# A change to a kernel

A Trainium2 kernel in raw Bass. Each change is traced through the code before it is run; then its result is given, and at the end why.

## The inputs

From the reference program:

~~~python
D_MODEL = 2048
BATCH = 1
SEQ = 256
DEPTH = 2
CHUNK = 64
N_A = DEPTH // 2
N_B = DEPTH - N_A
CONV_WIDTH = 31
SB_HEADS = 16
SB_HEAD_DIM = D_MODEL // SB_HEADS
Q_BLOCK = 128
PEER_HEADS = 8
N_KEYS = 128
N_EXPERTS = N_KEYS * N_KEYS
PEER_TOPK = 16
D_QUERY = 256
D_QHALF = D_QUERY // 2
TOKEN_BLOCK = 128
ALPHA = (2.0 * DEPTH) ** 0.25
DEEPNORM_BETA = (8.0 * DEPTH) ** -0.25
LN_EPS = 1e-5
kernel_name = "yoco_conformer_stickbreaking_peer"
_drawn_inputs = setup_inputs
def setup_inputs(seed: int = 0) -> dict:
    key = jax.random.key(seed)
    ks = jax.random.split(key, 20)
    D = D_MODEL
    f32 = jnp.float32
    nrm = lambda k, shape, scale: jax.random.normal(k, shape, f32) * scale
    return {
        "x": jax.random.normal(ks[0], (BATCH, SEQ, D), f32),
        "conv_w_in": nrm(ks[1], (N_A, D, 2 * D), D ** -0.5),
        "conv_b_in": nrm(ks[2], (N_A, 2 * D), 0.02),
        "conv_w_dw": nrm(ks[3], (N_A, CONV_WIDTH, 1, D), CONV_WIDTH ** -0.5),
        "conv_b_dw": nrm(ks[4], (N_A, D), 0.02),
        "conv_ln_g": 1.0 + nrm(ks[5], (N_A, D), 0.02),
        "conv_ln_b": nrm(ks[6], (N_A, D), 0.02),
        "conv_w_out": nrm(ks[7], (N_A, D, D), D ** -0.5 * DEEPNORM_BETA),
        "conv_b_out": nrm(ks[8], (N_A, D), 0.02),
        "attn_w_kv": jnp.concatenate([
            nrm(ks[9], (D, D), D ** -0.5),
            nrm(ks[10], (D, D), D ** -0.5 * DEEPNORM_BETA)], axis=1),
        "attn_w_q": nrm(ks[11], (N_B, D, D), D ** -0.5),
        "attn_w_o": nrm(ks[12], (N_B, D, D), D ** -0.5 * DEEPNORM_BETA),
        "peer_w_q": nrm(ks[13], (DEPTH, D, PEER_HEADS * D_QUERY), D ** -0.5),
        "peer_sub_keys": nrm(ks[14], (DEPTH, PEER_HEADS, 2, N_KEYS, D_QHALF), D_QHALF ** -0.5),
        "peer_u": nrm(ks[15], (DEPTH, N_EXPERTS, D), D ** -0.5),
        "peer_v": nrm(ks[16], (DEPTH, N_EXPERTS, D), DEEPNORM_BETA),
        "ln_g": 1.0 + nrm(ks[17], (DEPTH, 2, D), 0.02),
        "ln_b": nrm(ks[18], (DEPTH, 2, D), 0.02),
    }
def setup_inputs(seed=0):
    import zlib
    import numpy as np
    out = dict(_drawn_inputs(seed))
    spreads = {}
    factors = {}
    for name, (base, spread) in spreads.items():
        noise = np.random.default_rng([zlib.crc32(name.encode()), seed]).standard_normal(out[name].shape)
        drawn = base * np.exp(spread * noise) if base else spread * noise
        out[name] = __import__('jax').numpy.asarray(drawn.astype(out[name].dtype))
    for name, factor in factors.items():
        out[name] = (out[name] * factor).astype(out[name].dtype)
    return out
~~~

## The kernel

This version passes the check below. Parts that the changes do not touch are left out, as marked.

~~~python
from contextlib import ExitStack
import concourse.bass as bass
from concourse import mybir
F32 = mybir.dt.float32
F32R = mybir.dt.float32r
U32 = mybir.dt.uint32
F8 = mybir.dt.float8e4
ALU = mybir.AluOpType
ACT = mybir.ActivationFunctionType
AX_X = mybir.AxisListType.X
P = 128
LN_EPS = 1e-5
TOPK = 16
RING = 4
# ... lines 15 to 23 left out
LAST = 6
DOUBLE = 2
OPEN_TILES = 2
LN_STEPS = 13
LN_HEAD = 9
HEAD_STEPS = 31
PART_LOGITS = 1
# ... lines 31 to 37 stand in the diff
    _, S, D = x.shape
    KC = D // P
    TB = S // P
    W = conv_w_dw.shape[1]
    PAD = W - 1
    HEADS = D // P
    LAYERS, PH, _, NKEY, DQ = peer_sub_keys.shape
# ... lines 45 to 50 left out
    HALF = D // 2
# ... lines 52 to 64 left out
    Q = D // 512
    PANELS = 8
    assert TB == 2 and KC == 16 and Q == 4 and NKEY == P and DQ == P and HC == KC
    P_OUT, P_WQ = 2 * PANELS, [3 * PANELS, 8 * PANELS]
    P_K, P_V, P_Q, P_O = 4 * PANELS, 5 * PANELS, 6 * PANELS, 7 * PANELS
    HALVES = 2 * PANELS
# ... lines 71 to 74 left out
    U_OUT, U_WQ = first_half(P_OUT), [first_half(n) for n in P_WQ]
    U_K, U_V, U_Q, U_O = first_half(P_K), first_half(P_V), first_half(P_Q), first_half(P_O)
    TOKEN_MAJOR = (range(U_OUT, U_OUT + HALVES), range(U_V, U_V + HALVES), range(U_O, U_O + HALVES))
    with ExitStack() as ctx:
        def sb(name, shape, dt=F32):
            return ctx.enter_context(nc.sbuf_tensor(name, shape, dt))
        def sem(name):
            return ctx.enter_context(nc.semaphore(name))
        ps = ctx.enter_context(nc.psum_tensor("ps", [P, 8, 512], F32))
        x_tok = sb("x_tok", [P, TB, D])
        ln_rows_at = nc.sbuf_base
        ln_rows = sb("ln_rows", [P, 2, D])
# ... lines 87 to 117 left out
        x_hi = nc.alloc_sbuf_tensor_at("x_hi", [P, KC, S], F32R, offset=x_chan_at)
        x_lo = nc.alloc_sbuf_tensor_at("x_lo", [P, KC, S], F32R, offset=work_at + 4 * 12288)
        conv_lo = nc.alloc_sbuf_tensor_at("conv_lo", [P, KC, S], F32R, offset=work_at + 4 * 4096)
        o_hi = nc.alloc_sbuf_tensor_at("o_hi", [P, KC, S], F32R, offset=work_at)
        o_lo = nc.alloc_sbuf_tensor_at("o_lo", [P, KC, S], F32R, offset=work_at + 4 * 8192)
        w_hi = nc.alloc_sbuf_tensor_at("w_hi", [P, 2, D], F32R, offset=ring_at + 4 * 2 * 2 * D)
        w_lo = nc.alloc_sbuf_tensor_at("w_lo", [P, 2, D], F32R, offset=ring_at + 4 * 3 * 2 * D)
# ... lines 125 to 130 left out
        more_add = nc.alloc_sbuf_tensor_at("more_add", [P, 2, HALF], F32, offset=x_chan_at + 4 * 2048)
        x_dot = nc.alloc_sbuf_tensor_at("x_dot", [P, KC, P], F32, offset=x_chan_at + 4 * 2048)
        last_v = nc.alloc_sbuf_tensor_at("last_v", [P, 2, HALF], F32, offset=x_chan_at)
        all_v = nc.alloc_sbuf_tensor_at("all_v", [P, D_RING, HALF], F32, offset=ln_rows_at)
# ... lines 135 to 144 left out
        conv = view(0, KC, S)
# ... lines 146 to 149 left out
        ch_rstd = view(9900, 2, S)
        pilot = view(12288 + 1200, S)
        ch_mean = view(12288 + 1500, S)
# ... lines 153 to 156 left out
        bias_row = view(11300, D)
# ... lines 158 to 170 left out
        sk_raw = view(16384, HC, P)
        sk_t = view(8704, HC, P)
        k_t = view(0, HEADS, S)
        v_tok = view(4096, TB, D)
        q_t = view(8192, HEADS, S)
        AW = S + P
# ... lines 177 to 183 stand in the diff
        open_row = [sem(f"open_row{i}") for i in range(OPEN_TILES)]
        g_row = [sem(f"g_row{i}") for i in range(G_RING)]
        v_all = [sem(f"v_all{i}") for i in range(D_RING)]
        v_last = [sem(f"v_last{i}") for i in range(D_RING)]
        vec_t, vec_taken = sem("vec_t"), sem("vec_taken")
        xt_ready, xt_taken = sem("xt_ready"), sem("xt_taken")
# ... lines 190 to 192 left out
        conv_split, o_split = sem("conv_split"), sem("o_split")
        w_rounded, w_split = sem("w_rounded"), sem("w_split")
        w_hi_used = sem("w_hi_used")
        proj = sem("proj")
# ... lines 197 to 202 left out
        ch_stat, ch_steps, ch_act = sem("ch_stat"), sem("ch_steps"), sem("ch_act")
# ... lines 204 to 236 left out
        def panel_chan(slot):
            return ring[:, slot, :].rearrange("p (c n) -> p c n", c=KC)
        def panel_tok(slot):
            return ring[:, slot, :].rearrange("p (c n) -> p c n", c=2)
        def landed(n):
            if n < P_OUT:
                return n // RING + 1
            return P_OUT // RING + (n - P_OUT) // 2 + 1
        def raw_half(u):
            slot, m = (u // 2) % 2, u % 2
            if any(u in r for r in TOKEN_MAJOR):
                return panel_tok(slot)[:, m, :]
            return panel_chan(slot)[:, :, m * P:(m + 1) * P]
        def half_as(buf, u):
            v = buf[:, u % 2, :]
            return v if any(u in r for r in TOKEN_MAJOR) else v.rearrange("p (c n) -> p c n", c=KC)
        def buffer_free(u):
            return max(IN_HALVES, IN_HALVES + u - 1)
        def u_tile(s):
            m = (s + U_RING - OPEN_TILES) % U_RING
            return ring[:, m // 2, (m % 2) * D:(m % 2 + 1) * D]
# ... lines 258 to 267 left out
        def add_tile(k):
            if k < 4:
                return work[:, 16384 + k * HALF:16384 + (k + 1) * HALF]
# ... lines 271 to 277 left out
        def last_row(k):
            if k < 2:
                return last_v[:, k, :]
            return work[:, (k - 2) * HALF:(k - 1) * HALF]
        def last_weight(j):
            return work[:, 2 * HALF + j * P:2 * HALF + (j + 1) * P]
        def dense_bank(tb, q):
            return Q * tb + q
        def coef_bank(tb):
            return (Q + 2) * tb
        def mix_bank(tb, b):
# ... lines 289 to 294 stand in the diff
            return (c + 2) * CHUNK_STEPS if c < KC // 2 else (KC // 2 + 2) * CHUNK_STEPS + (c - KC // 2) * (CHUNK_STEPS - 1)
        block = ctx.enter_context(nc.Block())
# ... lines 297 to 303 stand in the diff
                sp.dma_start(panel_chan(n % RING), by_columns(w)[:, :, col:col + 256]).then_inc(panel[n % RING], 16)
            def load_rows(n):
                if n and n % 2 == 0:
                    sp.wait_ge(ln_steps[n - 1], norm_at(n - 1, TB))
                for i, w in enumerate((ln_g, ln_b)):
                    sp.dma_start(ln_rows[:, i, :], w[n // 2, n % 2:n % 2 + 1, :].partition_broadcast(P)) \
                      .then_inc(rows_loaded, 16)
            def load_keys(layer):
# ... lines 312 to 318 stand in the diff
                sp.dma_start(vec_raw[at:at + KC, :], w.rearrange("l (r p) -> (l r) p", p=P)).then_inc(vec_loaded, 16)
            taps_by_row = conv_w_dw.rearrange("l w o (c p) -> (l w o c) p", p=P)
            RT = W * KC // 4
            sp.dma_start(taps_raw[0:RT, :, :], taps_by_row.rearrange("(r q) p -> q r p", q=RT)).then_inc(vec_loaded, 16)
            sp.dma_start(bias_row, conv_b_out[0:1, :].partition_broadcast(P)).then_inc(bias_loaded, 16)
            for n in range(RING // 2, RING):
                load_chan(w_in, n, (n % 2) * D + (n // 2) * 256)
            load_keys(0)
            with sp.Fori(1, 2 * PANELS // RING) as i:
                for s in range(RING):
                    sp.wait_ge(proj, 2 * RING * i + (2 * s - 2 * RING + (2 if s % 2 else 3)))
                    sp.dma_start(panel_chan(s), by_columns(w_in)[:, :, bass.ds(i * 512 + ((s % 2) * D + (s // 2) * 256), 256)]) \
                      .then_inc(panel[s], 16)
            def load_split(w, n, p, token_major=False, col=0):
                local = n - P_OUT
                if local < 2:
                    sp.wait_ge(proj, IN_HALVES - 5 + local)
                elif n >= P_K + 2 or n < P_K:
                    sp.wait_ge(w_split, 2 * (local - 1))
                if token_major:
                    to, src = panel_tok(local % 2), by_columns(w)[:, 2 * p:2 * p + 2, col:col + D]
                else:
                    to, src = panel_chan(local % 2), by_columns(w)[:, :, p * 256:p * 256 + 256]
                sp.dma_start(to, src).then_inc(panel[local % 2], 16)
# ... lines 343 to 348 left out
            def load_v(layer):
                rows = peer_v[layer]
                full = NKEY // D_RING - 1
                sp.wait_ge(u_used, (layer * TB * GROUPS + 1) * ND + 1)
                sp.wait_ge(u_turned, (layer * TB * GROUPS + 1) * 2 * NT + 2)
                for k in range(D_RING):
                    weighed = layer * ROUNDS * SETS // 2 + (k + 1) * (ROUNDS // D_RING) * SETS // 2
                    sp.wait_ge(set_weighed, weighed)
                    sp.wait_ge(set_weighed_pool, weighed)
                    sp.wait_ge(d_used, layer * NKEY + k + 1)
                    sp.dma_start(all_v[:, k, :], rows[k * P:(k + 1) * P, HALF:D]).then_inc(v_all[k], 16)
                with sp.Fori(1, full) as i:
                    for k in range(D_RING):
                        sp.wait_ge(d_used, i * D_RING + (layer * NKEY + k + 1))
                        sp.dma_start(all_v[:, k, :], rows[bass.ds(i * (D_RING * P) + k * P, P), HALF:D]).then_inc(v_all[k], 16)
                sp.wait_ge(mix_taken, 2 + BATCHES * TB * (layer + 1))
                for k in range(D_RING):
                    if k == 2:
                        sp.wait_ge(d_used, D_RING + layer * NKEY + 2 * HALF // P)
                    row = full * D_RING + k
                    sp.dma_start(last_row(k), rows[row * P:(row + 1) * P, HALF:D]).then_inc(v_last[k], 16)
                sp.wait_ge(d_used, D_RING + layer * NKEY + full * D_RING)
                load_rows(2 * layer + 1)
            load_v(0)
            sp.wait_ge(g_used, G_RING + ADDS - 1)
# ... lines 374 to 380 left out
            for p in range(PANELS):
                load_split(attn_w_o[0], P_O + p, p, True)
                if p == 2:
                    sp.wait_ge(o_split, HEADS)
# ... lines 385 to 388 left out
            for tb in range(TB):
                for half in range(2):
                    sp.wait_ge(ln_steps[3], row_done(3, tb, 2 * half + 1))
                    cols = slice(half * (D // 2), (half + 1) * (D // 2))
                    sp.dma_start(out[0, tb * P:(tb + 1) * P, cols], x_tok[:, tb, cols]).then_inc(stored, 16)
            sp.wait_ge(stored, 16 * TB * 2)
        @block.gpsimd
        def _(pool):
            pool.memset(ones[:, :], 1.0).then_inc(consts, 1)
            pool.memset(mean_ones, 1.0 / D).then_inc(consts, 1)
# ... lines 399 to 409 left out
            pool.tensor_scalar(alpha_ident[:, :], ident[:, :], ALPHA, None, ALU.mult).then_inc(consts, 1)
            def split_half(u):
                pool.wait_ge(w_rounded, u + 1)
                pool.wait_ge(proj, buffer_free(u))
                whole = u in TOKEN_MAJOR[0]
                for q in range(Q):
                    part = slice(q * 512, (q + 1) * 512) if whole else (slice(None), slice(q * Q, (q + 1) * Q))
                    last = pool.tensor_tensor(out=half_as(w_lo, u)[:, part] if whole else half_as(w_lo, u)[:, part[1], :],
                                              in0=raw_half(u)[:, part] if whole else raw_half(u)[:, part[1], :],
                                              in1=(half_as(w_hi, u)[:, part] if whole else half_as(w_hi, u)[:, part[1], :]).bitcast(F32),
                                              op=ALU.subtract)
                last.then_inc(w_split, 1)
            for layer in range(LAYERS):
                pool.wait_ge(w_split, U_WQ[layer])
                def copy_numbers(half, tb, slots, copies):
                    pool.tensor_copy(index_now[:, half, :], index[:, tb, slots]).then_inc(index_copied, 1)
                    pool.wait_ge(index_copied, copies)
                    pool.sem_inc(pool_tick, 1)
# ... lines 428 to 430 left out
                def gather_tile(half, s, turns, uses):
# ... lines 432 to 435 left out
                    pool.sem_inc(pool_tick, 1)
# ... lines 437 to 450 left out
                for u in range(HALVES):
# ... lines 452 to 457 left out
                    if u == HALVES - 2:
                        pool.wait_ge(w_split, U_WQ[layer] + HALVES - 2)
                        for s in range(2, 4):
                            issue(first_tile(s), 0, s, first_row(s))
                pool.wait_ge(w_split, U_WQ[layer] + HALVES)
                for s in range(4, 6):
                    issue(first_tile(s), 0, s, first_row(s))
                pool.wait_ge(proj, 2 * (P_WQ[layer] + PANELS))
# ... lines 466 to 490 left out
                for r in range(ROUNDS):
                    for m in range(SETS // 2, SETS):
                        n = r * SETS + m
                        pool.wait_ge(set_used, layer * ROUNDS * SETS + n + 1)
                        pool.tensor_tensor(out=hot_set[:, m, 0, :, :], in0=hot_8[:, n * PAIR:(n + 1) * PAIR, :],
                                           in1=by_slot[:, 1, 2, n * PAIR:(n + 1) * PAIR].unsqueeze(2).to_broadcast([P, PAIR, P]),
                                           op=ALU.mult).then_inc(set_weighed_pool, 1)
# ... lines 498 to 501 left out
                def gather_adds(half, first_slot, count, copies, n):
                    pool.tensor_copy(index_add[:, half, :, 0:count], index_v[:, :, first_slot]).then_inc(index_copied, 1)
                    pool.wait_ge(index_copied, copies)
                    pool.sem_inc(pool_tick, 1)
                    for k in range(TB * count):
                        pool.wait_ge(g_used, n + k)
                        pool.sem_inc(pool_tick, 1)
# ... lines 509 to 514 left out
                                    i * (2 * G_RING) + (layer * ADDS + half * G_RING + 1))
                for n in range(LOOP_ADDS, TILES):
                    gather_add(n)
                if layer == 0:
                    pool.wait_ge(d_used, D_RING + NKEY)
                    pool.wait_ge(w_split, U_K)
                    for u in range(2):
# ... lines 522 to 535 stand in the diff
                        for c in range(4):
                            mm = pe.transpose(ps[:, Q * tb + j, c * P:(c + 1) * P],
                                              x_tok[:, tb, (4 * j + c) * P:(4 * j + c + 1) * P], ident[:, :])
                        mm.then_inc(xt_ready, 1)
            def passes(k, u, hi, lo, cols, x_cols):
                for w, xx in ((w_hi, hi), (w_hi, lo), (w_lo, hi)):
                    yield half_as(w, u)[:, k, cols] if cols is not None else half_as(w, u), xx[:, k, x_cols]
            def multiply_chan(u, j, split_from=None):
                for k in range(KC):
                    if split_from is not None and k % 4 == 0:
                        pe.wait_ge(x_split, split_from + k // 4 + 1)
                    for t, (w, xx) in enumerate(passes(k, u, x_hi, x_lo, slice(0, P), slice(0, S))):
                        mm = pe.matmul(ps[:, j, 0:S], w, xx, start=(k == 0 and t == 0), stop=(k == KC - 1 and t == 2))
                mm.then_inc(proj, 1)
            def split_chan(u0, taken0, split_from):
                with pe.Fori(0, HALVES // 8) as i:
                    for j in range(8):
# ... lines 553 to 559 stand in the diff
                            mm.then_inc(bank_sum, 1)
                        if k == 0 and bank_free is not None:
                            bank_free(Q * tb + q)
                        for t, (w, xx) in enumerate(passes(k, u0 + k, hi, lo, None, slice(tb * P, (tb + 1) * P))):
                            mm = pe.matmul(ps[:, Q * tb + q, :], xx, w[:, q * 512:(q + 1) * 512],
# ... lines 565 to 571 stand in the diff
                    if k < KC - 2:
                        multiply(k, 1).then_inc(proj, 1)
                mm.then_inc(first_sum, 1)
                for k in range(KC - 2, KC):
                    multiply(k, 1).then_inc(proj, 1)
            def residual(tb, q):
                return pe.matmul(ps[:, Q * tb + q, :], alpha_ident[:, :], x_tok[:, tb, q * 512:(q + 1) * 512],
                                 start=True, stop=True, skip_group_check=True)
            pe.wait_ge(consts, 9)
            turn_x(0)
            def claim(tb, q):
                ident_16 = ident[:, :].bitcast(mybir.dt.bfloat16)
                pe.matmul(ps[:, Q * tb + q, :], ident_16[:, 0:P], ident_16.unsqueeze(1).to_broadcast([P, 2, 2 * P]),
                          start=True, stop=True, skip_group_check=True).then_inc(bank_claimed, 1)
# ... lines 586 to 598 stand in the diff
                    mm.then_inc(proj, 1)
            def hidden(first, last):
# ... lines 601 to 608 stand in the diff
            pe.transpose(ps[:, 6, 0:nv], vec_raw[0:nv, :], ident[0:nv, 0:nv]).then_inc(vec_t, 1)
            RT = W * KC // 4
            for r in range(4):
                mm = pe.transpose(ps[:, 7, r * RT:(r + 1) * RT], taps_raw[0:RT, r, :], ident[0:RT, 0:RT])
            mm.then_inc(vec_t, 1)
            for q in range(2):
                claim(1, q)
            for bank in range(1, 4):
                hidden_bank(0, bank)
# ... lines 618 to 620 left out
            for k in range(PILOT):
                mm = pe.matmul(ps[:, 7, 0:S], pilot_ones, conv[:, k, :], start=(k == 0), stop=(k == PILOT - 1))
# ... lines 623 to 627 left out
            pe.wait_ge(ch_steps, 1)
            for n in range(KC):
# ... lines 630 to 633 left out
                mm = pe.matmul(ps[:, 7, 0:S], mean_ones, conv[:, n, :], start=(n == 0), stop=(n == KC - 1), skip_group_check=True)
                if n == KC - 1:
                    mm.then_inc(ch_stat, 1)
                pe.wait_ge(squared, n + 1)
                mm = pe.matmul(ps[:, 6, 0:S], mean_ones, squares[:, n, :], start=(n == 0), stop=(n == KC - 1), skip_group_check=True)
            mm.then_inc(ch_stat, 1)
            pe.wait_ge(ch_steps, 2)
            pe.wait_ge(x_biased, 2 * TB)
            biased(1, 3)
# ... lines 643 to 649 stand in the diff
                    pe.wait_ge(sk_loaded, 16 * (layer + 1))
                    for j in range(HC // 4):
                        pe.wait_ge(x_split, 16 * layer + Q + j + 1)
                        for c in range(4):
                            mm = pe.transpose(ps[:, Q + j, c * P:(c + 1) * P], sk_raw[:, 4 * j + c, :], ident[:, :])
                        mm.then_inc(sk_ready, 1)
# ... lines 656 to 664 left out
                def query_product(m, k, w, xx, start=False, stop=False):
                    return pe.matmul(ps[:, m % 8, 0:S], half_as(w, U_WQ[layer] + m)[:, k, :], xx[:, k, :], start=start, stop=stop,
                                     skip_group_check=True)
                def first_query_half():
                    pe.wait_ge(w_rounded, U_WQ[layer] + 1)
                    for k in range(KC):
                        if k % 4 == 0:
                            pe.wait_ge(xt_taken, 8 * (1 + 2 * layer) + Q + k // 4 + 1)
                        query_product(0, k, w_hi, x_hi, start=(k == 0))
                    pe.wait_ge(w_split, U_WQ[layer] + 1)
                    for k in range(KC):
                        query_product(0, k, w_lo, x_hi)
                    for k in range(KC):
                        if k % 4 == 0:
                            pe.wait_ge(x_split, 16 * layer + Q + k // 4 + 1)
                        mm = query_product(0, k, w_hi, x_lo, stop=(k == KC - 1))
                    mm.then_inc(w_hi_used, 1)
                    pe.sem_inc(proj, 1)
                def query_half(m):
                    pe.wait_ge(w_rounded, U_WQ[layer] + m + 1)
# ... lines 685 to 687 left out
                    for k in range(KC):
                        query_product(m, k, w_hi, x_hi, start=(k == 0))
                        mm = query_product(m, k, w_hi, x_lo)
# ... lines 691 to 693 left out
                    pe.wait_ge(w_split, U_WQ[layer] + m + 1)
                    for k in range(KC):
                        mm = query_product(m, k, w_lo, x_hi, stop=(k == KC - 1))
                    mm.then_inc(proj, 1)
# ... lines 698 to 821 left out
            split_tok(U_V, x_hi, x_lo, lambda k: None, False, lambda b: pe.wait_ge(chunk_taken, 8 + 16 + 8 + b + 1))
            for t in range(-2, HEADS + 3):
                if t + 2 < HEADS:
                    h = t + 2
                    pe.wait_ge(v_taken, Q + h + 1 if h < 2 else 8)
                    pe.wait_ge(w_split, U_Q + h + 1)
# ... lines 828 to 841 left out
                if 0 <= t - 3:
# ... lines 843 to 849 left out
                    pe.matmul(ps[:, b, P:S], v_tok[:, 1, h * P:(h + 1) * P], att[:, h % 5, S:AW],
                              start=False, stop=True, skip_group_check=True).then_inc(o_ready, 1)
                if 0 <= t - 1 < HEADS:
# ... lines 853 to 859 left out
                    pe.matmul(ps[:, b, S:AW], tri[:, :], soft[:, h % 3, S:AW], start=True, stop=True,
                              skip_group_check=True).then_inc(rest_ready, 1)
# ... lines 862 to 868 left out
        def _(act):
            act.sem_inc(chunk_taken, 8)
            act.sem_inc(mix_taken, 2)
            act.sem_inc(u_taken, 2)
            act.sem_inc(score_taken, 8)
            def take_x(n, tb):
                for j in range(Q):
# ... lines 876 to 878 left out
                    act.activation(to[:, 4 * j:4 * j + 4, tb * P:(tb + 1) * P],
                                   ps[:, b, :].rearrange("p (a b) -> p a b", a=4), ACT.Copy).then_inc(xt_taken, 1)
# ... lines 881 to 886 left out
            def round_half(u, whole_half_used=True):
                if u % 2 == 0:
                    n = P_OUT + u // 2
                    act.wait_ge(panel[n % 2], 16 * landed(n))
                if whole_half_used:
                    act.wait_ge(proj, buffer_free(u))
                act.activation(half_as(w_hi, u), raw_half(u), ACT.Copy).then_inc(w_rounded, 1)
# ... lines 894 to 906 left out
            def gate_of(i, b):
                act.wait_ge(proj, i * 8 + (2 * b + 2))
                act.sem_inc(act_tick, 1)
                act.wait_ge(glu_done, i * 4 + (b + 3))
                act.sem_inc(act_tick, 1)
                act.activation(sig[:, b % 2, :], ps[:, b, S:2 * S], ACT.Sigmoid,
                               bias=gate_bias(i * 4 + (KC + b))).then_inc(sig_ready, 1)
            def square(k, count):
                act.wait_ge(shifted, k + count)
                act.activation(squares[:, k:k + count, :], conv[:, k:k + count, :], ACT.Square).then_inc(squared, count)
# ... lines 917 to 919 left out
            def place_residual(tb, q):
                act.wait_ge(x_biased, 2 * TB)
                act.wait_ge(bank_claimed, 2 + q + 1 if tb == 0 else q + 1)
                act.activation(ps[:, Q * tb + q, :], x_tok[:, tb, q * 512:(q + 1) * 512], ACT.Copy).then_inc(res_placed, 1)
# ... lines 924 to 935 left out
            for u in range(2):
                round_half(U_OUT + u)
            place_residual(0, 3)
            for k in range(KC - 2, KC):
                square(k, 1)
            act.preload_act_table(ACT.Sqrt)
            act.wait_ge(ch_steps, 4)
# ... lines 943 to 949 stand in the diff
                act.activation(x_hi[:, k, :], conv[:, k, :], ACT.Copy).then_inc(ch_act, 1)
            for k in range(4):
                swish(k)
            for u in range(2, HALVES):
                round_half(U_OUT + u)
                if u + 2 < KC:
                    swish(u + 2)
            def peer(layer):
# ... lines 958 to 973 left out
                def round_query_half(m):
                    act.wait_ge(w_hi_used, HALVES * layer + m - 1)
                    act.wait_ge(w_split, U_WQ[layer] + m - 1)
                    round_half(U_WQ[layer] + m, False)
                for m in range(HALVES):
                    if m and m % 2 == 0:
                        take_scores(m // 2 - 1)
                    if m + 2 < HALVES:
                        round_query_half(m + 2)
                    act.wait_ge(proj, 2 * P_WQ[layer] + m + 1)
# ... lines 984 to 988 left out
                    if m == HALVES - 4:
# ... lines 990 to 1012 left out
                def weigh_hot(i, step, off, b):
                    for k in range(BATCH):
                        last = act.activation(hot_1[:, b, k, :], hot_1[:, b, k, :], ACT.Copy,
                                              scale=by_slot[:, 0, 2, bass.ds(i * (2 * BATCH * step) + ((2 * off + b) * BATCH + k), 1)])
                    last.then_inc(hot_ready, 1)
# ... lines 1018 to 1021 left out
                def take_turned(tb, i):
                    for e in range(NT):
                        n = (layer * TB + tb) * GROUPS * NT + e
                        for h in range(2):
                            act.wait_ge(u_turned, i * (2 * NT) + (2 * NT + 2 * n + h + 1))
                            act.sem_inc(act_tick, 1)
                            act.wait_ge(h_steps, i * (2 * NT) + (2 * n + h + 1))
                            act.sem_inc(act_tick, 1)
# ... lines 1030 to 1071 left out
                def weigh_set(i, m):
                    act.wait_ge(set_used, i * SETS + (layer * ROUNDS * SETS + m + 1))
                    for k in range(PAIR):
                        token = i * (SETS * PAIR) + m * PAIR + k
                        last = act.activation(hot_set[:, m, 0, k, :], hot_8[:, token, :], ACT.Copy,
                                              scale=by_slot[:, 1, 2, token:token + 1])
                    last.then_inc(set_weighed, 1)
# ... lines 1079 to 1087 left out
                act.wait_ge(d_used, D_RING + layer * NKEY + (2 * HALF + LAST // TB * P) // P)
# ... lines 1089 to 1100 left out
            for u in range(U_K + 2, U_Q + 2):
                round_half(u)
                c = u - 2
                if c < U_V:
                    act.wait_ge(proj, IN_HALVES + c + 1)
                    act.activation(k_t[:, c - U_K, :], ps[:, c % 8, 0:S], ACT.Copy).then_inc(chunk_taken, 1)
                elif c == U_Q - 1:
                    act.wait_ge(first_sum, 2)
                    for b in (0, 1, 2, 3, 6, 7, 4, 5):
                        if b == 6:
                            act.wait_ge(proj, 2 * P_Q)
                        act.activation(v_tok[:, b // Q, (b % Q) * 512:(b % Q + 1) * 512], ps[:, b, :], ACT.Copy).then_inc(v_taken, 1)
            act.preload_act_table_set("natural_log_exp_and_others")
            for t in range(-1, HEADS + 3):
                if t + 3 < HEADS + 2:
                    round_half(U_Q + t + 3)
                if t + 1 < HEADS:
                    h = t + 1
                    act.wait_ge(proj, IN_HALVES + U_Q + h + 1)
# ... lines 1120 to 1144 left out
        def _(dve):
            dve.sem_inc(u_used, ND)
            dve.sem_inc(h_taken, NT)
            dve.sem_inc(g_used, G_RING)
            dve.sem_inc(glu_done, 4)
            dve.memset(hpad[:, :, 0:PAD], 0.0).then_inc(conv_steps, 2 * CHUNK_STEPS)
            dve.wait_ge(bias_loaded, 16)
            dve.wait_ge(xt_ready, KC // 4 * TB)
            for tb in range(TB):
                for c in range(2):
                    cols = slice(c * HALF, (c + 1) * HALF)
                    dve.scalar_tensor_tensor(out=x_tok[:, tb, cols], in0=x_tok[:, tb, cols], scalar=ALPHA,
                                             in1=bias_row[:, cols], op0=ALU.mult, op1=ALU.add).then_inc(x_biased, 1)
# ... lines 1158 to 1161 left out
            def gated(i, b, to):
                dve.wait_ge(sig_ready, i * 4 + (b + 1))
                dve.scalar_tensor_tensor(out=to, in0=ps[:, b, 0:S], scalar=column(i * 4 + b),
                                         in1=sig[:, b % 2, :], op0=ALU.add, op1=ALU.mult).then_inc(glu_done, 1)
            def chunk_of(i, b):
                return conv[:, bass.ds(i * 4 + b, 1), :].rearrange("p a b -> p (a b)")
# ... lines 1168 to 1170 left out
            def chunk_taps(i, b, at, with_pilot):
# ... lines 1172 to 1175 left out
                dve.tensor_scalar(acc_c[:, e, 0, :], pad[:, 0:S], tap_c[:, e, 0:1],
                                  column(i * 4 + (NB_IN + b)), ALU.mult, ALU.add).then_inc(conv_steps, 1)
                if with_pilot:
                    dve.scalar_tensor_tensor(out=acc_c[:, e, 1, :], in0=pad[:, 1:1 + S], scalar=tap_c[:, e, 1:2],
                                             in1=pilot, op0=ALU.mult, op1=ALU.subtract).then_inc(conv_steps, 1)
                else:
                    dve.tensor_scalar(acc_c[:, e, 1, :], pad[:, 1:1 + S], tap_c[:, e, 1:2], None, ALU.mult).then_inc(conv_steps, 1)
                for w in range(2, W):
                    dve.wait_ge(conv_steps, at + w)
                    dve.scalar_tensor_tensor(out=acc_c[:, e, w % 2, :], in0=pad[:, w:w + S], scalar=tap_c[:, e, w:w + 1],
                                             in1=acc_c[:, e, w % 2, :], op0=ALU.mult, op1=ALU.add).then_inc(conv_steps, 1)
                dve.wait_ge(conv_steps, at + W + 1)
                return dve.tensor_tensor(out=chunk_of(i, b), in0=acc_c[:, e, 0, :], in1=acc_c[:, e, 1, :], op=ALU.add)
            def convolve(first, last):
                with dve.Fori(first, last) as i:
# ... lines 1191 to 1207 left out
            dve.tensor_copy(pilot, ps[:, 7, 0:S]).then_inc(ch_steps, 1)
            dve.wait_ge(ch_steps, 1)
            dve.wait_ge(conv_steps, tap_at(KC // 2))
            for q in range(2):
                c = conv[:, 4 * q:4 * q + 4, :]
                dve.tensor_tensor(out=c, in0=c, in1=pilot.unsqueeze(1).to_broadcast([P, 4, S]), op=ALU.subtract).then_inc(shifted, 4)
            convolve_last()
            def split_half(u):
                dve.wait_ge(w_rounded, u + 1)
# ... lines 1217 to 1223 stand in the diff
            dve.tensor_tensor(out=ch_msq, in0=ch_mean, in1=ch_mean, op=ALU.mult).then_inc(ch_steps, 1)
            dve.wait_ge(ch_steps, 3)
# ... lines 1226 to 1238 stand in the diff
            dve.wait_ge(ch_act, 1)
            dve.reciprocal(ch_rstd[:, 0, :], ch_rstd[:, 1, :]).then_inc(ch_steps, 1)
            divide(0)
            def conv_low(k):
                dve.wait_ge(ch_act, 2 * k + 3)
                dve.tensor_tensor(out=conv_lo[:, k, :], in0=conv[:, k, :], in1=x_hi[:, k, :].bitcast(F32),
# ... lines 1245 to 1262 stand in the diff
                for q in range(Q - taken):
                    wait_bank(q)
                    dve.bn_stats(stats[:, tb, q, :], ps[:, Q * tb + q, :]).then_inc(ln_steps[n], 1)
                if taken:
                    dve.wait_ge(dense_stats, (n // 2) * TB * taken + (tb + 1) * taken)
                dve.wait_ge(ln_steps[n], at + 4)
                dve.bn_aggr(mv[:, tb, :], stats[:, tb, :, :]).then_inc(ln_steps[n], 1)
                dve.wait_ge(ln_steps[n], at + 5)
                dve.tensor_scalar(lnv[:, tb, 0:1], mv[:, tb, 1:2], LN_EPS, None, ALU.add).then_inc(ln_steps[n], 1)
# ... lines 1272 to 1274 left out
                for c in range(2):
                    cols = slice(c * HALF, (c + 1) * HALF)
                    of = ps[:, Q * tb + 2 * c:Q * tb + 2 * c + 2, :].rearrange("p a b -> p (a b)")
                    dve.scalar_tensor_tensor(out=of, in0=of, scalar=mv[:, tb, 0:1], in1=ln_rows[:, 0, cols],
                                             op0=ALU.subtract, op1=ALU.mult).then_inc(ln_steps[n], 1)
# ... lines 1280 to 1282 left out
                for q in range(Q):
                    cols = slice(q * 512, (q + 1) * 512)
                    dve.scalar_tensor_tensor(out=x_tok[:, tb, cols], in0=ps[:, Q * tb + q, :], scalar=lnv[:, tb, 2:3],
                                             in1=ln_rows[:, 1, cols], op0=ALU.mult, op1=ALU.add).then_inc(ln_steps[n], 1)
            def top16(values, indices, table, rows, at, done):
                for r in range(rows):
                    dve.max(values(r)[:, 0:8], table(r)).then_inc(done, 1)
                dve.wait_ge(done, at + rows)
                for r in range(rows):
                    dve.max_index(indices(r)[:, 0:8], values(r)[:, 0:8], table(r)).then_inc(done, 1)
                dve.wait_ge(done, at + 2 * rows)
                for r in range(rows):
                    dve.match_replace(table(r), values(r)[:, 0:8], table(r), -3.0e38).then_inc(done, 1)
                dve.wait_ge(done, at + 3 * rows)
                for r in range(rows):
                    dve.max(values(r)[:, 8:16], table(r)).then_inc(done, 1)
                dve.wait_ge(done, at + 4 * rows)
                for r in range(rows):
                    dve.max_index(indices(r)[:, 8:16], values(r)[:, 8:16], table(r)).then_inc(done, 1)
                dve.wait_ge(done, at + 5 * rows)
# ... lines 1303 to 1306 left out
            def route_pairs(layer, h):
                done = route[layer]
                at = head_at(h) + 20
                dve.tensor_tensor(out=pair_s[:, :, :].rearrange("p t (a b) -> p t a b", a=TOPK),
                                  in0=key_s[:, :, 2 * h, :].unsqueeze(3).to_broadcast([P, TB, TOPK, TOPK]),
                                  in1=key_s[:, :, 2 * h + 1, :].unsqueeze(2).to_broadcast([P, TB, TOPK, TOPK]),
                                  op=ALU.add).then_inc(done, 1)
# ... lines 1314 to 1316 left out
            def part_numbers(layer, tb, half):
# ... lines 1318 to 1321 left out
                dve.tensor_tensor(out=logits[:, heads, :], in0=best, in1=best[:, :, 0:1].to_broadcast([P, HH, TOPK]),
                                  op=ALU.subtract).then_inc(done, 1)
# ... lines 1324 to 1332 left out
            def part_key(layer, tb, half, c):
# ... lines 1334 to 1339 left out
                dve.tensor_tensor(out=hot_s, in0=row_f[:, c, slots].unsqueeze(2).to_broadcast([P, HS, TOPK]),
                                  in1=iota_f[:, 0:TOPK].unsqueeze(1).to_broadcast([P, HS, TOPK]), op=ALU.is_equal).then_inc(done, 1)
                dve.wait_ge(done, at + 1)
                dve.tensor_tensor(out=hot_hk, in0=hot_hk, in1=keys[:, :, c, :].unsqueeze(2).to_broadcast([P, HH, TOPK, TOPK]),
                                  op=ALU.mult).then_inc(done, 1)
                dve.wait_ge(done, at + 2)
                dve.tensor_reduce(row_e[:, tb, c, slots], hot_s, AX_X, ALU.add).then_inc(done, 1)
                dve.wait_ge(done, at + 3)
            def part_index(layer, tb, half):
# ... lines 1349 to 1351 left out
                dve.scalar_tensor_tensor(out=row_f[:, 0, slots], in0=row_e[:, tb, 0, slots], scalar=float(NKEY), in1=row_e[:, tb, 1, slots],
                                         op0=ALU.mult, op1=ALU.add).then_inc(done, 1)
                dve.wait_ge(done, at + 13)
                dve.tensor_scalar(index[:, tb, slots], row_f[:, 0, slots], float(layer * NEXP), None, ALU.add).then_inc(done, 1)
                dve.tensor_scalar(index_v[:, tb, slots], row_f[:, 0, slots], 2.0, float(2 * layer * NEXP), ALU.mult, ALU.add).then_inc(done, 1)
                dve.wait_ge(route_exp, 2 * TB * layer + 2 * tb + half + 1)
                dve.tensor_reduce(gsum[:, 0, heads], logits[:, heads, :], AX_X, ALU.add).then_inc(done, 1)
# ... lines 1359 to 1361 left out
                dve.tensor_tensor(out=gate[:, tb, slots].rearrange("p (h k) -> p h k", k=TOPK), in0=logits[:, heads, :],
                                  in1=gsum[:, 1, heads].unsqueeze(2).to_broadcast([P, HH, TOPK]), op=ALU.mult).then_inc(done, 1)
                dve.wait_ge(done, at + 18)
            def x_low(n, tb):
                for j in range(Q):
                    b = Q * tb + j
                    dve.wait_ge(xt_taken, 8 * n + b + 1)
                    part = (slice(None), slice(4 * j, 4 * j + 4), slice(tb * P, (tb + 1) * P))
                    dve.tensor_tensor(out=x_lo[part], in0=ps[:, b, :].rearrange("p (a b) -> p a b", a=4),
                                      in1=x_hi[part].bitcast(F32), op=ALU.subtract).then_inc(x_split, 1)
            def peer(layer):
                def sublayer_sum(tb, q):
# ... lines 1374 to 1377 left out
                    else:
                        dve.wait_ge(proj, 2 * P_WQ[layer])
# ... lines 1380 to 1387 left out
                def dot(tb, tile, landed_in, landed_at, slot):
                    dve.wait_ge(landed_in, landed_at)
                    dve.scalar_tensor_tensor(out=tile, in0=tile, scalar=1.0, in1=x_tok[:, tb, :],
                                             op0=ALU.mult, op1=ALU.mult, accum_out=coef[:, tb, slot]).then_inc(u_used, 1)
                def take_dot(tb, e, steps, slot):
                    dve.wait_ge(h_steps, steps)
                    block = ps[:, 2 + e, 0:P]
                    dve.scalar_tensor_tensor(out=block, in0=block, scalar=1.0, in1=ident[:, :],
                                             op0=ALU.mult, op1=ALU.mult, accum_out=coef[:, tb, slot]).then_inc(h_taken, 1)
# ... lines 1397 to 1417 left out
                def weights(tb):
                    dve.wait_ge(gelu_done, layer * TB + tb + 1)
                    dve.tensor_tensor(out=coef[:, tb, :], in0=coef[:, tb, :], in1=gate[:, tb, :], op=ALU.mult).then_inc(coef_done, 1)
                def add(landed_in, tile, tb, n, slot):
                    dve.wait_ge(landed_in, n[0])
                    dve.wait_ge(g_used, n[1])
                    dve.scalar_tensor_tensor(out=add_sum(tb), in0=tile, scalar=coef[:, tb, slot], in1=add_sum(tb),
                                             op0=ALU.mult, op1=ALU.add).then_inc(g_used, 1)
# ... lines 1426 to 1548 left out
            dve.wait_ge(w_split, U_K + 2)
# ... lines 1550 to 1608 left out
~~~

## The check

Each version is built for the chip and then run in the instruction-level simulator with its race detector on. The run must end, and the outputs must be finite and agree with the reference within bounds. A version can fail by a data race, a semaphore race, a deadlock, NaN or inf, wrong values, a read of memory that it has not written, or a refusal by the build. The simulator fills memory that was never written with NaN and refuses most reads of bytes that still belong to an earlier tile.

## Change 1, to the kernel above

~~~diff
--- before.py
+++ after.py
@@ -31,7 +31,7 @@
 PART_INDEX = 15
 PART_STEPS = 18
 PILOT = 4
-CH_DIVIDED = (7, 9, 11, 13)
+CH_GROUPS = ((0, 1), (1, 4), (4, 8), (8, 12), (12, 16))
 EARLY_HEADS = 4
 def build(nc, x, conv_w_in, conv_b_in, conv_w_dw, conv_b_dw, conv_ln_g, conv_ln_b, conv_w_out, conv_b_out,
           attn_w_kv, attn_w_q, attn_w_o, peer_w_q, peer_sub_keys, peer_u, peer_v, ln_g, ln_b, out):
@@ -177,7 +177,9 @@
         att = view(16384, 5, AW)
         soft = view(16384 + 5 * AW, 3, AW)
         consts = sem("consts")
-        x_loaded, vec_loaded, bias_loaded = sem("x_loaded"), sem("vec_loaded"), sem("bias_loaded")
+        x_loaded = [sem(f"x_loaded{i}") for i in range(TB)]
+        first_part = [sem(f"first_part{i}") for i in range(4)]
+        vec_loaded, bias_loaded = sem("vec_loaded"), sem("bias_loaded")
         rows_loaded, sk_loaded, stored = sem("rows_loaded"), sem("sk_loaded"), sem("stored")
         panel = [sem(f"panel{i}") for i in range(RING)]
         u_row = [sem(f"u_row{i}") for i in range(U_RING)]
@@ -289,6 +291,8 @@
             return 2 * tb + b
         def adds_by(r):
             return 3 * (r + 1) // 2
+        def divided(k):
+            return next(7 + 2 * g for g, (first, last) in enumerate(CH_GROUPS) if first <= k < last)
         def add_sum(tb):
             return ps[:, Q * tb:Q * tb + Q // 2, :].rearrange("p a b -> p (a b)")
         def tap_at(c):
@@ -297,7 +301,7 @@
         @block.sync
         def _(sp):
             for tb in range(TB):
-                sp.dma_start(x_tok[:, tb, :], x[0, tb * P:(tb + 1) * P, :]).then_inc(x_loaded, 16)
+                sp.dma_start(x_tok[:, tb, :], x[0, tb * P:(tb + 1) * P, :]).then_inc(x_loaded[tb], 16)
             def by_columns(w):
                 return w.rearrange("(c p) n -> p c n", p=P)
             def load_chan(w, n, col):
@@ -312,7 +316,9 @@
                 sp.dma_start(sk_raw, peer_sub_keys[layer].rearrange("h c k d -> k (h c) d")).then_inc(sk_loaded, 16)
             w_in = conv_w_in[0]
             for n in range(RING // 2):
-                load_chan(w_in, n, n * D)
+                for j in range(4):
+                    rows = slice(4 * j, 4 * j + 4)
+                    sp.dma_start(panel_chan(n)[:, rows, :], by_columns(w_in)[:, rows, n * D:n * D + 256]).then_inc(first_part[j], 16)
             sp.dma_start(vec_raw[0:NB_IN, :], conv_b_in.rearrange("l (r p) -> (l r) p", p=P)).then_inc(vec_loaded, 16)
             for i, w in enumerate((conv_b_dw, conv_ln_g, conv_ln_b)):
                 at = NB_IN + i * KC
@@ -522,14 +528,16 @@
                         split_half(U_K + u)
         @block.tensor
         def _(pe):
+            for n in range(RING // 2):
+                pe.sem_inc(panel[n], 16)
             pe.sem_inc(d_used, D_RING)
             pe.sem_inc(u_turned, 2 * NT)
             pe.sem_inc(h_steps, 2)
             pe.sem_inc(set_used, SETS)
             def turn_x(n):
                 for tb in range(TB):
-                    if n == 0 and tb == 0:
-                        pe.wait_ge(x_loaded, 16 * TB)
+                    if n == 0:
+                        pe.wait_ge(x_loaded[tb], 16)
                     for j in range(KC // 4):
                         if n:
                             pe.wait_ge(ln_steps[n - 1], row_done(n - 1, tb, j))
@@ -553,7 +561,7 @@
                         pe.wait_ge(w_split, i * 8 + (u0 + j + 1))
                         pe.wait_ge(chunk_taken, i * 8 + (taken0 + j + 1))
                         multiply_chan(u0 + j, j, None if j else split_from)
-            def split_tok(u0, hi, lo, ready, add, bank_free=None):
+            def split_tok(u0, hi, lo, ready, add, bank_free=None, low_last=False):
                 def multiply(k, tb):
                     for q in range(Q):
                         if k == KC - 1 and q:
@@ -565,7 +573,22 @@
                                            start=(not add and k == 0 and t == 0), stop=(k == KC - 1 and t == 2),
                                            skip_group_check=True)
                     return mm
+                def multiply_low_last(k, tb):
+                    products = list(passes(k, u0 + k, hi, lo, None, slice(tb * P, (tb + 1) * P)))
+                    for t, (w, xx) in enumerate(products):
+                        if t == 2 and tb == 0:
+                            pe.wait_ge(w_split, u0 + k + 1)
+                        for q in range(Q):
+                            mm = pe.matmul(ps[:, Q * tb + q, :], xx, w[:, q * 512:(q + 1) * 512], start=False, stop=False,
+                                           skip_group_check=True)
+                    return mm
                 for k in range(KC):
+                    if low_last and k < KC - 2:
+                        pe.wait_ge(w_rounded, u0 + k + 1)
+                        ready(k)
+                        multiply_low_last(k, 0)
+                        multiply_low_last(k, 1).then_inc(proj, 1)
+                        continue
                     pe.wait_ge(w_split, u0 + k + 1)
                     ready(k)
                     mm = multiply(k, 0)
@@ -586,13 +609,16 @@
             def biased(tb, q):
                 pe.matmul(ps[:, Q * tb + q, :], ident[:, :], x_tok[:, tb, q * 512:(q + 1) * 512],
                           start=True, stop=True, skip_group_check=True)
-            def hidden_bank(i, bank):
+            def hidden_bank(i, bank, opening=False):
                 pe.wait_ge(glu_done, i * 4 + (bank + 1))
                 for kind in range(2):
                     panel_now = 2 * (bank // 2) + kind
-                    if bank % 2 == 0:
+                    if bank % 2 == 0 and not opening:
                         pe.wait_ge(panel[panel_now], i * 16 + 16)
                     for k in range(KC):
+                        if opening and k % 4 == 0:
+                            pe.wait_ge(first_part[k // 4], 16 * (kind + 1))
+                            pe.wait_ge(xt_taken, KC // 4 * (TB - 1) + k // 4 + 1)
                         mm = pe.matmul(ps[:, bank, kind * S:(kind + 1) * S],
                                        panel_chan(panel_now)[:, k, (bank % 2) * P:(bank % 2 + 1) * P],
                                        x_chan[:, k, :], start=(k == 0), stop=(k == KC - 1))
@@ -601,8 +627,7 @@
                 with pe.Fori(first, last) as i:
                     for bank in range(4):
                         hidden_bank(i, bank)
-            pe.wait_ge(xt_taken, KC // 4 * TB)
-            hidden_bank(0, 0)
+            hidden_bank(0, 0, True)
             pe.wait_ge(vec_loaded, 16 * 5)
             nv = NB_IN + 3 * KC
             pe.wait_ge(xt_taken, KC // 4 * TB)
@@ -643,7 +668,7 @@
             pe.wait_ge(ch_steps, 4)
             biased(1, 2)
             pe.wait_ge(res_placed, 6)
-            split_tok(U_OUT, x_hi, conv_lo, lambda k: pe.wait_ge(conv_split, k + 1), True)
+            split_tok(U_OUT, x_hi, conv_lo, lambda k: pe.wait_ge(conv_split, k + 1), True, None, True)
             def peer(layer):
                 turn_x(1 + 2 * layer)
                 def turn_keys():
@@ -943,7 +968,7 @@
             act.activation(ch_rstd[:, 1, :], ch_rstd[:, 0, :], ACT.Sqrt).then_inc(ch_act, 1)
             act.preload_act_table(ACT.Silu)
             def swish(k):
-                act.wait_ge(ch_steps, CH_DIVIDED[k // 4])
+                act.wait_ge(ch_steps, divided(k))
                 act.activation(conv[:, k, :], conv[:, k, :], ACT.Silu, scale=vec[:, NB_IN + KC + k:NB_IN + KC + k + 1],
                                bias=vec[:, NB_IN + 2 * KC + k:NB_IN + 2 * KC + k + 1]).then_inc(ch_act, 1)
                 act.wait_ge(ch_act, 2 * k + 2)
@@ -1217,7 +1242,13 @@
                 dve.wait_ge(proj, buffer_free(u))
                 dve.tensor_tensor(out=half_as(w_lo, u), in0=raw_half(u), in1=half_as(w_hi, u).bitcast(F32),
                                   op=ALU.subtract).then_inc(w_split, 1)
-            split_half(U_OUT)
+            def split_part(u, c):
+                cols = slice(c * HALF, (c + 1) * HALF)
+                return dve.tensor_tensor(out=half_as(w_lo, u)[:, cols], in0=raw_half(u)[:, cols],
+                                         in1=half_as(w_hi, u)[:, cols].bitcast(F32), op=ALU.subtract)
+            dve.wait_ge(w_rounded, U_OUT + 1)
+            dve.wait_ge(proj, buffer_free(U_OUT))
+            split_part(U_OUT, 0)
             dve.wait_ge(ch_stat, 2)
             dve.tensor_copy(ch_mean, ps[:, 7, 0:S]).then_inc(ch_steps, 1)
             dve.wait_ge(ch_steps, 2)
@@ -1226,13 +1257,15 @@
             dve.wait_ge(ch_stat, 3)
             dve.scalar_tensor_tensor(out=ch_rstd[:, 0, :], in0=ps[:, 6, 0:S], scalar=LN_EPS, in1=ch_msq,
                                      op0=ALU.add, op1=ALU.subtract).then_inc(ch_steps, 1)
-            def centre(q):
-                c = conv[:, 4 * q:4 * q + 4, :]
-                dve.tensor_tensor(out=c, in0=c, in1=ch_mean.unsqueeze(1).to_broadcast([P, 4, S]), op=ALU.subtract).then_inc(ch_steps, 1)
-            def divide(q):
-                dve.wait_ge(ch_steps, CH_DIVIDED[q] - 1)
-                c = conv[:, 4 * q:4 * q + 4, :]
-                dve.tensor_tensor(out=c, in0=c, in1=ch_rstd[:, 0:1, :].to_broadcast([P, 4, S]), op=ALU.mult).then_inc(ch_steps, 1)
+            def centre(g):
+                first, last = CH_GROUPS[g]
+                c = conv[:, first:last, :]
+                dve.tensor_tensor(out=c, in0=c, in1=ch_mean.unsqueeze(1).to_broadcast([P, last - first, S]), op=ALU.subtract).then_inc(ch_steps, 1)
+            def divide(g):
+                first, last = CH_GROUPS[g]
+                dve.wait_ge(ch_steps, divided(first) - 1)
+                c = conv[:, first:last, :]
+                dve.tensor_tensor(out=c, in0=c, in1=ch_rstd[:, 0:1, :].to_broadcast([P, last - first, S]), op=ALU.mult).then_inc(ch_steps, 1)
             dve.wait_ge(shifted, KC)
             dve.wait_ge(squared, KC)
             centre(0)
@@ -1245,18 +1278,27 @@
                                   op=ALU.subtract).then_inc(conv_split, 1)
             centre(1)
             conv_low(0)
+            split_part(U_OUT, 1).then_inc(w_split, 1)
             divide(1)
+            split_half(U_OUT + 1)
             conv_low(1)
-            split_half(U_OUT + 1)
+            centre(2)
+            divide(2)
             for k in range(2, 4):
                 conv_low(k)
-            for q in range(2, 4):
-                centre(q)
-                divide(q)
-            for u in range(2, HALVES):
+            split_half(U_OUT + 2)
+            centre(3)
+            divide(3)
+            split_half(U_OUT + 3)
+            conv_low(4)
+            centre(4)
+            divide(4)
+            split_half(U_OUT + 4)
+            conv_low(5)
+            for u in range(5, HALVES):
                 split_half(U_OUT + u)
-                if u + 2 < KC:
-                    conv_low(u + 2)
+                if u + 1 < KC:
+                    conv_low(u + 1)
             def norm(n, tb, wait_bank, between=None):
                 taken = early_banks(n)
                 at = norm_at(n, tb) - taken
~~~

### Trace

1. The hunks in order.
- `CH_DIVIDED` becomes `CH_GROUPS`, five channel groups. This concerns `ch_steps`.
- `x_loaded` becomes one semaphore per `tb`; four `first_part` semaphores are new.
- `divided(k)` gives 7 + 2g.
- The x loads increment `x_loaded[tb]`.
- Panels 0 and 1 each load as four row parts, incrementing `first_part[j]`.
- TensorE adds 16 to `panel[0]` and `panel[1]`, and `turn_x(0)` waits per `tb`.
- `split_tok` gains `low_last` and `multiply_low_last` (banks 0 to 7, `proj`, `w_rounded`, `w_split`).
- `hidden_bank` gains `opening`, with waits on `first_part` and `xt_taken`; the full `xt_taken` wait before bank 0 goes.
- The U_OUT call passes `low_last=True`.
- `swish` waits on `divided(k)`.
- VectorE gets `split_part`, regrouped `centre`/`divide`, and a new interleaving.

2. `ch_steps` by hand. The pilot copy gives 1, the mean copy 2, `ch_msq` 3, the variance 4, `centre(0)` 5, the reciprocal 6 and `divide(0)` 7. Then centre and divide 1 give 8 and 9, group 2 gives 10 and 11, group 3 gives 12 and 13, group 4 gives 14 and 15. `divided(0)` is 7, `divided(1..3)` 9, `divided(4..7)` 11, `divided(8..11)` 13 and `divided(12..15)` 15. `divide(g)` waits on one less, which is its own centre, or the reciprocal for g = 0. The groups cover 0 to 15 once. The counts agree.

3. `x_loaded[tb]`: each has one DMA of 16 and a wait of 16, so each wait names one transfer. VectorE's in-place write of `x_tok` waits `xt_ready, KC // 4 * TB` = 8, so all transposes have read `x_tok` first. This closes.

4. The first panels. The load loop is `for n in range(RING // 2)` around `for j in range(4)`, with `.then_inc(first_part[j], 16)`. RING is 4, so n is 0 and 1. The issue order is (n0,j0), (n0,j1), (n0,j2), (n0,j3), (n1,j0) and so on. Each `first_part[j]` therefore has two DMAs: panel 0's rows 4j to 4j+3, and panel 1's same rows. Nothing on the sync queue waits between them, so both are in flight together.

5. The waits: `pe.wait_ge(first_part[k // 4], 16 * (kind + 1))`. `panel_now = 2 * (bank // 2) + kind` gives panel 0 for kind 0 and panel 1 for kind 1 at bank 0. Kind 0, k = 0 waits `first_part[0]` >= 16 and reads `panel_chan(0)[:, 0, 0:128]`. Kind 1 waits for 32, the total of both, which is sound.

Does 16 mean that panel 0's part has landed? A DMA raises its semaphore in unit steps as each of up to 16 engines finishes, and the Trainium skill (DMA: Bandwidth & Descriptors) states that completion is not FIFO per issuing engine. It also states that two DMAs in flight on one semaphore can fill each other's count. For example, 15 engines of (n0,j0) plus one of (n1,j0) make 16 while eight partitions of panel 0 may still be in flight. Another possible mix is 16 from panel 1's part and 0 from panel 0's.

6. Does another wait order it? Before the opening matmul, TensorE passes `x_loaded`, `consts`, `glu_done` and `xt_taken`. `x_loaded` concerns earlier DMAs to `x_tok`; `xt_taken` comes from ScalarE copies. `panel[0]` no longer tracks a DMA: it is raised by `pe.sem_inc(panel[n], 16)`, and `opening` skips its wait anyway. Nothing else gates panel 0's data. The 16 wait can thus be met by different increments, and this stays open as a fault for j = 0 to 3.

7. Later waits on `panel[0]`: at i = 1 the wait is 32, that is TensorE's 16 plus the Fori DMA. That DMA is issued after a `proj` wait, which TensorE raises after its own `sem_inc`. No mixing there.

8. The opening's `xt_taken` wait is 4 + k//4 + 1, so 5 at k = 0 and 8 at k = 12. With the tb-then-j order of `take_x`, that covers both token blocks of channels 4j to 4j+3. Bank 0 was emptied at count 1, and counts 6 to 8 concern banks 5 to 7, so there is no bank conflict with the write to bank 0. The later bank 6 transpose still waits for 8.

9. `multiply_low_last`. For tb 0 the products with `w_hi` need `w_rounded` >= u0+k+1 and `conv_split` >= k+1; the third product, with `w_lo`, waits `w_split`. tb 1 follows on the same engine. `proj` rises once per k, on the last matmul of tb 1, as before. `start=False` throughout matches the `add` case, whose banks hold residuals. k = 14 and 15 use the old path. Writers of `w_hi` and `w_lo` wait on `buffer_free(u)`, which needs `proj` from half u-2. This closes.

10. `split_part(U_OUT, 0)` has no increment; part 1 carries `w_split`. Both run on VectorE, a strict FIFO whose next operation does not start until the pipe empties, and the two halves write disjoint columns; neither reads the other's output. Part 1 finishing follows part 0. U_OUT is token-major, so `[:, cols]` slices [P, D] legally, and w_hi and w_lo start on the same partition.

11. Deadlock check of the interleaving, u counted from U_OUT. `conv_low(0)` needs `ch_act` 3, from `swish(0)` at `ch_steps` 7: already given. `conv_low(1)` follows `divide(1)`, 9. `conv_low(2..3)` follow `swish(2..3)`, also at 9. `split_half(2)` needs ScalarE's rounding 2, which needs TensorE k = 0, which has `conv_split` 1 and `w_split` 1. `split_half(3)` needs rounding 3, behind `swish(4)` at 11 (given) and TensorE k = 1, which has `w_split` 2. `split_half(4)` needs `swish(5)` at 11 and k = 2, which has `conv_split` 3 and `w_split` 3. In the loop, u = 5 needs rounding 5, behind `swish(6)` at 11, and k = 3, with `conv_split` 4. A middle trip, u = 8: rounding 8 follows `swish(9)` at 13, given, and k = 6, with `conv_split` 7 given by `conv_low(6)` at u = 5. u = 14 issues `conv_low(15)`, and u = 15 none. No cycle.

12. Weighing. The grouping, interleaving and `low_last` order hold. The fault is the shared `first_part[j]`: the wait for 16 has two unordered DMA producers, with no other wait behind it. It sits at the kernel's first projection, and the ambiguity exists on every schedule, even if the bytes happen to land in order. The race detector is forecast to report a semaphore race there; a data race on panel 0 is the same fault seen from the memory side and ranks second.

Verdict before the run: it fails with a semaphore race (chance of passing: 12 in 100).

### Result

The version failed with a semaphore race.

~~~text
SemaphoreRace: PE (I-2715) waits for semaphore $103 first_part0 >= 16, which can be met by SP (I-72) (incremented it to 16) and also by SP (I-76) (incremented it to 32): on hardware the wait may pass after either.
~~~

## Trying a fix

Steps 4 and 5 found this fault. The message's `first_part0` >= 16 is the kind 0 wait at k = 0; SP's I-72 and I-76 are the row part 0 loads of panels 0 and 1, both in flight. Each panel's part needs its own semaphore, for all four parts.

~~~diff
--- before.py
+++ after.py
@@ -179,5 +179,5 @@
         consts = sem("consts")
         x_loaded = [sem(f"x_loaded{i}") for i in range(TB)]
-        first_part = [sem(f"first_part{i}") for i in range(4)]
+        first_part = [[sem(f"first_part{n}_{j}") for j in range(4)] for n in range(RING // 2)]
         vec_loaded, bias_loaded = sem("vec_loaded"), sem("bias_loaded")
         rows_loaded, sk_loaded, stored = sem("rows_loaded"), sem("sk_loaded"), sem("stored")
@@ -319,5 +319,5 @@
                 for j in range(4):
                     rows = slice(4 * j, 4 * j + 4)
-                    sp.dma_start(panel_chan(n)[:, rows, :], by_columns(w_in)[:, rows, n * D:n * D + 256]).then_inc(first_part[j], 16)
+                    sp.dma_start(panel_chan(n)[:, rows, :], by_columns(w_in)[:, rows, n * D:n * D + 256]).then_inc(first_part[n][j], 16)
             sp.dma_start(vec_raw[0:NB_IN, :], conv_b_in.rearrange("l (r p) -> (l r) p", p=P)).then_inc(vec_loaded, 16)
             for i, w in enumerate((conv_b_dw, conv_ln_g, conv_ln_b)):
@@ -618,5 +618,5 @@
                     for k in range(KC):
                         if opening and k % 4 == 0:
-                            pe.wait_ge(first_part[k // 4], 16 * (kind + 1))
+                            pe.wait_ge(first_part[kind][k // 4], 16)
                             pe.wait_ge(xt_taken, KC // 4 * (TB - 1) + k // 4 + 1)
                         mm = pe.matmul(ps[:, bank, kind * S:(kind + 1) * S],
~~~

Each of the eight semaphores now has one DMA of 16 and one wait for 16, so no other transfer can meet it. Kind 0 and kind 1 at bank 0 read panels 0 and 1, which matches the index `kind`. Four more semaphores are allocated, and left-out lines hide part of the total. A second fault in the new `w_split` or `ch_steps` interleaving could still show, though the counts of steps 2, 9 and 11 hold on recount. Chance of passing: 83 in 100.

The patched version passed the check.

The pass confirms that one semaphore per part clears the race, within the simulator; the patched version was not run on a chip. The patch cures the fault: each wait names one transfer, and all eight loads may still be in flight together. It gives up four more semaphores. The forecast's doubt about their total, which rested on left-out lines, is settled by the build. The other hunks passed only together; none is proven alone.

## Why change 1 failed

The deciding rule is on the Trainium skill's page DMA: Bandwidth & Descriptors: two DMAs in flight on one semaphore can fill each other's count, so a wait for one DMA's share does not show that this DMA has landed. Before the change, `load_chan` loaded each of these panels on its own semaphore, `panel[n % RING]`. On a chip the faulty wait could pass with part of panel 0 still stale; that is not run.

The trace in hindsight. Steps 4 to 6 decided it.

Step 5's "eight partitions of panel 0 may still be in flight" is right: eight is one engine's share of a 128-partition copy. Its last sentence is false. Both parts are 128-partition copies on the same queue and so run on the same 16 engines, and an engine's increment lands only after that engine's earlier writes, its increment for panel 0's part included. Panel 1's part therefore cannot give 16 while panel 0's gives 0. The mix of 15 and one remains possible, so the verdict does not depend on that sentence.

Step 6's "`panel[0]` no longer tracks a DMA" holds for the first load alone; step 7 names a later load that still raises it.

Step 10's "does not start until the pipe empties" is too strong: the Trainium skill (VectorE: DVE Perf Modes) says that a next operation which is not held starts earlier. Between the two parts VectorE waits for later operations of its own queue, such as the copy to `ch_mean`, so the step's conclusion does not need that sentence.

The patched version keeps the regrouped `ch_steps`, the split halves and `low_last`, so its pass settles, for the simulator, the forecast's doubt about a second fault there. Step 8 rested on the `take_x` order, part of which is left out.

To carry over. When several transfers share a semaphore, check each wait below its total. An increment that the wait does not count must be ordered after the wait or after the increments that it counts; where it is ordered after neither, the wait does not tell which transfer landed.
